# A change to a kernel

A Trainium2 kernel in raw Bass. Each change is traced through the code before it is run; then its result is given, and at the end why.

## The inputs

From the reference program:

~~~python
D_MODEL = 1024
BATCH = 1
SEQ = 512
DEPTH = 1
CHUNK = 64
N_META = 16
D_MIX = D_MODEL
HEAD_DIM = 64
LRU_WIDTH = D_MIX // 4
LRU_HEADS = LRU_WIDTH // HEAD_DIM
CONV_A = 4
LRU_C = 8.0
FOX_WIDTH = D_MIX // 2
FOX_HEADS = FOX_WIDTH // HEAD_DIM
Q_BLOCK = 128
RWKV_WIDTH = D_MIX - LRU_WIDTH - FOX_WIDTH
RWKV_HEADS = RWKV_WIDTH // HEAD_DIM
W_RANK = 64
A_RANK = 64
G_RANK = 128
V_RANK = 32
GN_EPS = 64e-5
A_COLS = 2 * LRU_WIDTH
B_COLS = 3 * FOX_WIDTH + FOX_HEADS
C_COLS = 3 * RWKV_WIDTH + W_RANK + A_RANK + G_RANK
D_IN = A_COLS + B_COLS + C_COLS
C_SPLITS = (RWKV_WIDTH, 2 * RWKV_WIDTH, 3 * RWKV_WIDTH, 3 * RWKV_WIDTH + W_RANK, 3 * RWKV_WIDTH + W_RANK + A_RANK)
D_FF = 2816
CONV_F = 3
EPS = 1e-6
DEPTH_2 = 2
GRID_W = 64
CTX_LEN = 256
A_Q_HEADS = 8
A_KV_HEADS = 2
A_GROUP = A_Q_HEADS // A_KV_HEADS
A_WINDOW = 128
A_BLOCK = 128
B_HEADS = 4
NA_ROWS = 8
NA_COLS = 16
C_CHANNELS = 256
C_CONV_WIDTH = 31
A_Q_W = A_Q_HEADS * HEAD_DIM
A_KV_W = A_KV_HEADS * HEAD_DIM
def setup_inputs(seed=0):
    out = dict(first_inputs(seed))
    for name, value in second_inputs(seed + 1).items():
        if name != "x":
            out[name + "_2"] = value
    return out
def setup_inputs(seed=0):
    import zlib
    import numpy as np
    out = dict(_drawn_inputs(seed))
    spreads = {}
    factors = {'lru_gate_a_b': 29.652,
     'lru_gate_x_b': 8.0,
     'rwkv_w_up': 8.0,
     'rwkv_ln_b': 5.088,
     'ctx_2': 7.267,
     'c_ctx_2': 2.995,
     'b_mod_2': 8.0,
     'a_sink_2': 42.024,
     'nat_bias_2': 64.0,
     'conv_b_2': 8.0,
     'conv_ln_g_2': 22.104,
     'conv_ln_b_2': 53.144}
    for name, (base, spread) in spreads.items():
        noise = np.random.default_rng([zlib.crc32(name.encode()), seed]).standard_normal(out[name].shape)
        drawn = base * np.exp(spread * noise) if base else spread * noise
        out[name] = jnp.asarray(drawn.astype(out[name].dtype))
    for name, factor in factors.items():
        out[name] = (out[name] * factor).astype(out[name].dtype)
    return out
~~~

## The kernel

This version passes the check below. Parts that the changes do not touch are left out, as marked.

~~~python
import collections
from contextlib import ExitStack
import numpy as np
import concourse.bass as bass
from concourse import mybir
F32 = mybir.dt.float32
ALU = mybir.AluOpType
ACT = mybir.ActivationFunctionType
AX = mybir.AxisListType
P = 128
D = 1024
KD = D // P
# ... lines 13 to 16 left out
HD = 64
# ... lines 18 to 22 left out
RW = 256
RW_HEADS = RW // HD
D_FF = 2816
FT = D_FF // P
CH = 16
NCH = T1 // CH
CPT = P // CH
# ... lines 30 to 48 left out
GRID_H = SEQ // GRID_W
# ... lines 50 to 55 left out
    at = NEAR_W * i - NEAR_W // 2
# ... lines 57 to 63 left out
    before = NEAR_KINDS[:NEAR_KINDS.index(i)]
    return sum(GRID_H * (b - a) for j in before for a, b in near_keys(j))
def constants():
    p = np.arange(P)
    f = np.float32
    parts = {}
    parts["ident"] = np.eye(P)
    parts["ones"] = np.ones((P, P))
    parts["fold"] = p[:, None] % 32 == np.arange(32)[None, :]
    parts["head_ones"] = (p[:, None] // HD == p[None, :] // HD)
    parts["head_mean"] = (p[:, None] % 32 // 16 == p[None, :] // HD) / 16
    parts["causal"] = np.where(p[None, :] <= p[:, None], 0, -NEG)
    same = p[:, None] // CH == p[None, :] // CH
    upper = same & (p[:, None] < p[None, :])
    upper_in = same & (p[:, None] <= p[None, :])
    lower = same & (p[:, None] > p[None, :])
# ... lines 80 to 86 stand in the diff
    parts["iota"] = np.broadcast_to(np.arange(CAP_L), (P, CAP_L))
    parts["token"] = p[:, None] + P * np.arange(NT2)[None, :]
    parts["low_half"] = (p[:, None] % HD) // CAP_C
    parts["band"] = np.concatenate([np.where(p[None, :] >= p[:, None], 0, -NEG), np.zeros((P, P + CTX)),
                                    np.where(p[None, :] <= p[:, None], 0, -NEG)], 1)
    rot = np.zeros((P, P))
    for m in range(P):
        first = (m % 32) < 16
        rot[m + 16 if first else m - 16, m] = -1.0 if first else 1.0
    parts["rot"] = rot
    n_freq = HD // 4
    inv = (f(10000.0) ** (-np.arange(n_freq, dtype=f) / f(n_freq))).astype(f)
    t = np.arange(SEQ)
# ... lines 100 to 103 left out
    parts["cos"] = np.cos(ang)
    parts["sin"] = np.sin(ang)
    masks = []
    for i, a, b in NEAR_PIECES:
        c0 = np.clip(NEAR_W * i + p % NEAR_W - NA_COLS // 2, 0, GRID_W - NA_COLS)[:, None]
        kc = np.arange(a, b)[None]
        masks.append(np.where((kc >= c0) & (kc < c0 + NA_COLS), 0, -NEG))
    parts["near_mask"] = np.concatenate(masks, 1)
    both = ("ident", "ones", "fold")
    first = [n for i, n in enumerate(parts) if i < first_only and n not in both]
    second = ["iota", "token", "low_half", "band"]
    inputs = [n for n in parts if n not in both and n not in first and n not in second]
    packed = []
    for names in (both, first, second, inputs):
        at, n = {}, 0
        for name in names:
            at[name] = (n, parts[name].shape[1])
            n += parts[name].shape[1]
        packed.append((np.ascontiguousarray(np.concatenate([np.asarray(parts[x], f) for x in names], 1)), at))
# ... lines 123 to 134 left out
    at, n = {}, 0
    for name in names:
        at[name] = n
# ... lines 138 to 160 left out
    def free(self, ins):
        ins.then_inc(self.sem, 1)
        self.n += 1
# ... lines 164 to 168 left out
class Stream:
    def __init__(self, ring, loaded, chunks, slots):
# ... lines 171 to 178 left out
        self.before, self.turn = [], []
        last = {}
        for n, s in enumerate(slots):
            self.before.append(last.get(s))
            self.turn.append(1 if s not in last else self.turn[last[s]] + 1)
# ... lines 184 to 200 left out
        for dst, src in self.ahead:
# ... lines 202 to 217 left out
def split(off, width):
    out, at = [], 0
    while at < width:
        n = min(width - at, BANK - (off + at) % BANK)
        out.append((at, n))
        at += n
    return out
def products(k, groups, evacuate, beside=None):
    nc = k.nc
    ready, free_v, free_s = k.sig["product"], k.sig["taken_v"], k.sig["taken_s"]
    places = groups[0]["places"]
    def turn(i):
        return i // 2 + 1
    with nc.Block() as block:
        @block.tensor
        def _(pe):
            for i, g in enumerate(groups):
# ... lines 235 to 250 left out
        def _(dve):
# ... lines 252 to 254 left out
            for i in range(0, len(groups), 2):
                dve.wait_ge(ready.sem, ready.of(i + 1))
                finish(steps, free_v.sem, evacuate(k, "v", i, steps))
            dve.wait_ge(free_v.sem, free_v.of((len(groups) + 1) // 2))
        @block.scalar
        def _(act):
# ... lines 261 to 263 left out
            for i in range(1, len(groups), 2):
                act.wait_ge(ready.sem, ready.of(i + 1))
                finish(steps, free_s.sem, evacuate(k, "s", i, steps))
            if len(groups) > 1:
                act.wait_ge(free_s.sem, free_s.of(len(groups) // 2))
# ... lines 269 to 271 left out
    ready.close(len(groups))
    free_v.close((len(groups) + 1) // 2)
    free_s.close(len(groups) // 2)
# ... lines 275 to 281 left out
def copy_out(k, who, out, src, scale=None, bias=None):
# ... lines 283 to 296 left out
    return nc.scalar.activation(out, src, ACT.Identity, **kw)
# ... lines 298 to 321 left out
        l, at = batch // 2, n * (batch % 2)
        dst = k.mod[:, l, at:at + n, :].rearrange("p (j b) w -> p j b w", b=2)
        src = bank[:, 2 * P:2 * P + 64].rearrange("p (b j w) -> p j b w", b=2, w=2)[:, 0:self.BATCH]
# ... lines 325 to 327 left out
def attention(k, pairs, prob, before=None):
# ... lines 329 to 334 left out
    with ExitStack() as ctx:
# ... lines 336 to 340 left out
        S = [k.psf[:, 2 * BANK * h:2 * BANK * (h + 1)] for h in range(2)]
# ... lines 342 to 346 left out
        with nc.Block() as block:
# ... lines 348 to 449 left out
            def _(act):
# ... lines 451 to 458 left out
                def copies(i):
# ... lines 460 to 464 left out
                    act.copy(probT[0:u["turn"], i % 2, 0:2 * nt, 0:u["n"]],
# ... lines 466 to 482 left out
def first_norm(k, xt, hT, dram, tables):
    nc, c1 = k.nc, k.c1
    ps = k.ps
# ... lines 486 to 492 left out
    with ExitStack() as ctx:
# ... lines 494 to 501 left out
        with nc.Block() as block:
# ... lines 503 to 518 left out
            def _(act):
# ... lines 520 to 529 left out
                for i in BY_ACT:
                    act.wait_ge(turned.sem, turned.of(2 * i + 2))
                    for j in range(4):
                        steps.free(act.activation(target(i, 1)[:, j, :], result(i, 1)[:, j, :], ACT.Identity,
# ... lines 534 to 572 left out
    for t, n, at in order:
# ... lines 574 to 579 left out
def first_block(k):
    nc = k.nc
    stream, c1 = k.stream, k.c1
    with ExitStack() as outer:
        hT = k.hT
        with ExitStack() as ctx:
            sb = k.alloc(ctx)
            OT = sb("OT", [P, 2, T1])
# ... lines 588 to 627 left out
def mixer_inputs(k, sb, hT, OT, G, bonusT, kap, bet, kti, rho, bend, kend, vv, Wend, forget):
    nc, c1, c, stream = k.nc, k.c1, k.c, k.stream
    ps = k.ps
# ... lines 631 to 649 left out
    at = 8 * T1
# ... lines 651 to 662 left out
    FORGET, FIRST_STORE = 12, 13
# ... lines 664 to 667 left out
        bank = 4 + 2 * (j % 2)
        return ps[:, bank:bank + 2, 0:HALF1]
    with nc.Block() as block:
        @block.tensor
        def _(pe):
            def project(i):
                n, j, kind, x = jobs[i]
# ... lines 675 to 679 left out
                if kind == "meta":
# ... lines 681 to 685 left out
                elif kind == "v":
# ... lines 687 to 691 left out
                else:
                    m = FOX_HEADS if kind == "forget" else P
                    lhs = (lambda c_: wf[:, c_, :]) if kind == "forget" else column_chunk(k, n, j)
                    for c_ in range(KD):
                        for h in range(2):
                            mm = pe.matmul(ps[0:m, bank + h, 0:HALF1], lhs(c_), hT[:, c_, h * HALF1:(h + 1) * HALF1],
# ... lines 698 to 701 left out
                if kind == "meta":
# ... lines 703 to 742 left out
        def _(act):
            steps = k.steps(act, "s")
            def evacuate(i):
                n, j, kind, x = jobs[i]
# ... lines 747 to 749 left out
                if kind == "mix":
                    y = act.activation(halves(pc[:, x, 1:T1 + 1]), src, ACT.Identity)
                elif kind == "xa":
                    y = act.activation(halves(xa[:, x, PAD:]), src, ACT.Identity)
                elif kind == "ya":
                    y = act.activation(halves(ya[:, x, :]), src, ACT.Gelu_apprx_tanh)
                elif kind == "forget":
                    y = act.activation(halves(f0), src[0:FOX_HEADS], ACT.Identity, bias=c1("fox_f_bias", 0)[0:FOX_HEADS])
                else:
# ... lines 759 to 762 left out
                    if kind == "meta":
                        for half in range(2):
                            b = slice(32 * half, 32 * half + N_META)
                            y = act.activation(stage[b, m % STAGES, 0:256], ps[b, bank, 0:256], ACT.Identity)
                            if half == 0:
                                steps(y)
                    elif kind == "v":
                        t = tokens[j][1]
                        y = act.activation(stage[0:t, m % STAGES, 0:256], ps[0:t, bank, 0:256], ACT.Identity)
                    else:
                        y = act.activation(halves(stage[:, m % STAGES, :]), src, ACT.Identity,
                                           scale=-HD ** -0.5 if kind == "q" else 1.0)
# ... lines 775 to 778 left out
            def store(m):
                n, j, kind, x = jobs[FIRST_STORE + m]
                if kind == "meta":
# ... lines 782 to 786 left out
                elif kind == "v":
                    t, at = tokens[j][1], SPILL_V + j * FOX_W + 256 * x
                    y = act.dma_start(k.spill[0:t, at:at + 256], stage[0:t, m % STAGES, 0:256])
                else:
                    at = (SPILL_Q if kind == "q" else SPILL_K) + x * T1
# ... lines 792 to 801 left out
            steps(act.activation(softplus[:, 1, :], softplus[:, 0, :], ACT.Identity, bias=k.one))
            act.activation(softplus[:, 2, :], softplus[:, 1, :], ACT.Ln).then_inc(logged.sem, 1)
            for i in range(len(jobs)):
# ... lines 805 to 816 left out
                elif i == 4:
                    for g in range(2):
                        read(4 + g, G[:, g, :], ACT.Identity)
# ... lines 820 to 830 left out
                elif i == FORGET:
                    act.wait_ge(forgot.sem, forgot.of(1))
                    steps(act.activation(f1, f1, ACT.Exp))
                    steps(act.activation(f2, f1, ACT.Identity, bias=k.one[0:FOX_HEADS]))
# ... lines 835 to 851 left out
        def _(dve):
            steps = k.steps(dve, "v")
            def shift(i):
# ... lines 855 to 858 left out
                steps(dve.tensor_tensor(d, pc[:, t, 0:T1], x, ALU.subtract))
# ... lines 860 to 875 left out
            dve.tensor_tensor(sg, cum[:, :, :], sg, ALU.subtract).then_inc(decays.sem, 1)
            for g in range(2):
                e = cum[:, g, CH - 1:T1:CH].unsqueeze(2).to_broadcast([P, NCH, CH])
                steps.free(dve.tensor_tensor(bend[:, g, :].rearrange("p (c t) -> p c t", t=CH), e,
                                             cum[:, g, :].rearrange("p (c t) -> p c t", t=CH), ALU.subtract))
# ... lines 881 to 893 left out
            steps(dve.tensor_copy(Wend[:, :, :], rho[:, :, CH - 1:T1:CH]))
# ... lines 895 to 933 left out
            steps(dve.tensor_tensor(f0, f0, f3, ALU.subtract))
# ... lines 935 to 970 left out
    decays.close(3)
    exps.close(4)
    for s in (squares, crossed, conved, forgot, scaled, doubled, rooted, mixed):
        s.close(1)
def delta_tiles(k, sb, OT, kap, bet, kti, rho, bend, kend, vv, Wend, modulation, decay):
    nc, c = k.nc, k.c
    ps = k.ps
    H = RW_HEADS
    NT = NTL + 1
    ns = [P] * NTL + [N_META]
    m = k.h1[:, :, :].rearrange("p a c -> p (a c)")[:, 0:5 * H * P].rearrange("p (a h t) -> p a h t", a=5, h=H)
    q = sb("pw", [P, 3, H, P])
# ... lines 983 to 990 stand in the diff
    fT = sb("fT", [P, 2, 2, CPT, HD])
    xs = sb("xs", [P, 2, 4, HD])
    made, moved, lifted, widened = (k.sig[n] for n in ("made", "moved", "lifted", "widened"))
    chained, stepped, written = (k.sig[n] for n in ("chained", "stepped", "out_taken"))
    multiplied, collected = k.sig["multiplied"], k.sig["collected"]
    MADE, CHAIN, OUT, MOD = 0, 4, 6, 7
# ... lines 997 to 1002 stand in the diff
        out = []
        def pe1(pe):
            for a, src in enumerate((kap, bend, kend, vv)):
                for g in range(2):
                    mm = pe.transpose(ps[0:n, a // 2, (a % 2) * RW + g * P:(a % 2) * RW + g * P + P], src[:, g, ts], c("ident"))
            return mm
        def tokens(e, copy, a):
            return [copy(tkn[0:n, 2 * a:2 * a + 2, :], ps[0:n, a, :].rearrange("p (a c) -> p a c", a=2))]
        out.append((pe1, lambda dve: tokens(dve, dve.tensor_copy, 0), lambda act: tokens(act, act.copy, 1)))
        def grams(kinds):
            def pe2(pe):
                for a, (l, r) in enumerate(kinds):
# ... lines 1015 to 1021 left out
        def masked(mask, dsts, bank):
            def f(dve):
                res = []
                for a, dst in enumerate(dsts):
                    for p in range(2):
                        src = ps[0:n, bank + p, a * 256:(a + 1) * 256].rearrange("p (g t) -> p g t", g=2)[:, :, 0:n]
                        mk = c(mask)[0:n, a * P:a * P + n].unsqueeze(1).to_broadcast([n, 2, n])
                        res.append(dve.tensor_tensor(m[0:n, dst, 2 * p:2 * p + 2, 0:n], src, mk, ALU.mult))
                return res
            return f
        out.append((grams(((bet, kap), (kti, kap), (bet, rho), (kti, rho))),
                    lambda dve: masked("mask_u", (0, 2), 0)(dve) + masked("mask_o", (3, 4), 2)(dve), None))
        out.append((grams(((kap, bet),)), masked("mask_l", (1,), 0), None))
        def mm4(bank, lhs, rhs):
            def f(pe):
                for h in range(H):
                    mm = pe.matmul(ps[0:n, bank, h * P:h * P + n], lhs[0:n, h, 0:n], rhs[0:n, h, 0:n], start=True, stop=True,
# ... lines 1039 to 1052 left out
        def head_cols(p, g):
            return slice(g * P + p * HD, g * P + p * HD + HD)
        def by_head(bank, col, lhs, rhs, a):
            def f(pe):
                for p in range(2):
                    for g in range(2):
                        s = head_cols(p, g)
                        mm = pe.matmul(ps[0:n, bank, col + s.start:col + s.stop], lhs[0:n, 2 * p + g, 0:n], rhs[0:n, a, s],
# ... lines 1061 to 1063 left out
        out.append((both(mm4(0, UT, U), mm4(1, U, UT)),
                    lambda dve: [dve.tensor_copy(v(U2), bank4(0)), dve.tensor_tensor(v(R), v(U), eye, ALU.add)],
                    lambda act: [act.copy(v(U2T), bank4(1))]))
        out.append((both(mm4(0, U2T, R), mm4(1, U2T, U2), mm4(2, U2, U2T)),
                    lambda dve: [dve.tensor_tensor(v(R), bank4(0), v(R), ALU.add), dve.tensor_copy(v(U), bank4(1))],
                    lambda act: [act.copy(v(UT), bank4(2))]))
        out.append((both(mm4(0, UT, R), mm4(1, U, UT)),
                    lambda dve: [dve.tensor_tensor(v(R), bank4(0), v(R), ALU.add)],
                    lambda act: [act.copy(v(U2T), bank4(1))]))
        out.append((both(mm4(0, U2T, R), by_head(1, 0, m[:, 2], tkn, 3)),
                    lambda dve: [dve.tensor_tensor(v(R), bank4(0), v(R), ALU.add)],
                    lambda act: [act.copy(w[0:n, 2, :], ps[0:n, 1, 0:RW])]))
        out.append((both(by_head(0, 0, R, tkn, 0), by_head(0, RW, R, w, 2)),
                    lambda dve: [dve.tensor_copy(w[0:n, 0:2, :], ps[0:n, 0, :].rearrange("p (a c) -> p a c", a=2))], None))
        def pe9(pe):
            for g in range(2):
                for p in range(2):
                    s, h = head_cols(p, g), 2 * p + g
                    o = ps[HD * p:HD * p + HD, 0, g * P:g * P + n]
                    pe.matmul(o, w[0:n, 0, s], m[0:n, 3, h, 0:n], start=True, stop=True, skip_group_check=True)
                    o = ps[HD * p:HD * p + HD, 1, g * P:g * P + n]
                    pe.matmul(o, tkn[0:n, 3, s], m[0:n, 4, h, 0:n], start=True, stop=False, skip_group_check=True)
                    mm = pe.matmul(o, w[0:n, 1, s], m[0:n, 3, h, 0:n], start=False, stop=True, skip_group_check=True)
            return mm
# ... lines 1088 to 1116 stand in the diff
    at = lambda t, s: S * t + s + 1
    shared = [(t, s) for t in range(NT) for s in range(S) if lists[t][s][2]]
    at_act = lambda t, s: sum(x <= (t, s) for x in shared)
    chunks = lambda t: range(CPT * t, CPT * t + ns[t] // CH) if 0 <= t < NT else ()
    slots = []
    for t in range(NT + 1):
        for s in range(S):
            link = CPT * (t - 1) + s
            slots.append((t if t < NT else None, s, link if link in chunks(t - 1) else None))
    rows = sb("rows", [P, 2 * P])
    BATCH, BATCHES = modulation.BATCH, modulation.batches
    copied, folded = k.sig["copied"], k.sig["folded"]
    with nc.Block() as block:
        @block.tensor
        def _(pe):
# ... lines 1132 to 1141 left out
            def link(i):
                t, ch = i // CPT, i % CPT
                it = t % 2
                pe.wait_ge(stepped.sem, stepped.of(i + 1))
                if ch == 0:
# ... lines 1147 to 1150 left out
                for p in range(2):
                    b = slice(HD * p, HD * p + HD)
                    for g in range(2):
                        if i + 1 < NCH:
                            mm = pe.matmul(ps[b, CHAIN + i % 2, g * HD:(g + 1) * HD], aT[b, it, g, ch, :], xs[b, g, i % 4, :],
# ... lines 1156 to 1158 left out
                for p in range(2):
                    b = slice(HD * p, HD * p + HD)
                    for g in range(2):
                        mm = pe.matmul(ps[b, OUT, g * P + ch * CH:g * P + ch * CH + CH], xs[b, g, i % 4, :],
                                       gT[b, it, g, ch * CH:ch * CH + CH], start=True, stop=True, skip_group_check=True)
                if i + 1 in (CPT * (t + 1), NCH):
# ... lines 1165 to 1183 left out
        def _(dve):
# ... lines 1185 to 1189 left out
            for n, (t, s, i) in enumerate(slots):
# ... lines 1191 to 1195 left out
                if i is not None:
                    u, ch = i // CPT, i % CPT
                    if i + 1 < NCH:
                        dve.wait_ge(chained.sem, chained.of(i + 1))
                        dve.tensor_tensor(xs[:, :, (i + 1) % 4, :], ps[:, CHAIN + i % 2, 0:2 * HD].rearrange("p (g j) -> p g j", g=2),
                                          fT[:, u % 2, :, ch, :], ALU.add).then_inc(stepped.sem, 1)
                    if i + 1 in (CPT * (u + 1), NCH):
# ... lines 1203 to 1205 left out
                                          hT_[:, u % 2, :, 0:m_], ALU.add).then_inc(written.sem, 1)
                batch, j = divmod(n, BATCH + 1)
                if batch < BATCHES and j == BATCH:
                    dve.wait_ge(folded.sem, folded.of(batch + 1))
                    modulation.collect(dve, batch, ps[:, MOD, :]).then_inc(collected.sem, 1)
            dve.wait_ge(written.sem, written.of(NT))
            dve.wait_ge(collected.sem, collected.of(BATCHES))
        @block.scalar
        def _(act):
            steps = k.steps(act, "s")
            def expand(t):
                n = ns[t]
                if t >= 1:
# ... lines 1219 to 1226 stand in the diff
            steps.tell(copied.sem)
            for n, (t, s, i) in enumerate(slots):
                if t is not None and lists[t][s][2]:
                    act.wait_ge(made.sem, made.of(at(t, s)))
                    for x in lists[t][s][2](act):
                        steps.free(x)
                    steps.tell(lifted.sem)
                batch, j = divmod(n, BATCH + 1)
                if batch < BATCHES and j == BATCH - 1:
                    act.wait_ge(multiplied.sem, multiplied.of(BATCH * (batch + 1)))
                    if batch:
                        act.wait_ge(folded.sem, folded.of(batch))
                    act.copy(rows[:, :], ps[:, MOD, 0:2 * P]).then_inc(copied.sem, 1)
# ... lines 1240 to 1261 left out
def group_norm(k, sb, OT, bonusT, G):
    nc, c, c1, ps = k.nc, k.c, k.c1, k.ps
# ... lines 1264 to 1270 left out
    with nc.Block() as block:
        @block.tensor
        def _(pe):
# ... lines 1274 to 1286 left out
            for g in range(2):
                for h in range(2):
                    b = slice(32 * (2 * g + h), 32 * (2 * g + h) + 32)
# ... lines 1290 to 1326 left out
def log1p_fix(dve, steps, z, w, lnw, tmp):
    steps(dve.tensor_scalar(tmp, w, -1.0, None, ALU.add))
    steps(dve.tensor_tensor(tmp, z, tmp, ALU.subtract))
# ... lines 1330 to 1332 left out
def forgetting(k, qT, kT, v, decay, mixT):
# ... lines 1334 to 1336 left out
        at, n = place[t]
# ... lines 1338 to 1342 left out
    for t in reversed(range(5)):
        at, n = place[t]
        width = at + n
        for hp in range(FOX_HEADS // 2):
            heads = [slice(HD * h, HD * h + HD) for h in range(2)]
            pairs.append(dict(n=n, width=width, sink=None, turn=P if t else N_META, before=None if hp else forbid(t),
                              scores=[[(0, qT[b, hp, at:at + n], kT[b, hp, 0:width])] for b in heads],
                              adds=[[(0, decay[0:n, 2 * hp + h, 0:width])] for h in range(2)],
                              tiles=[(place[s][0], slice(0, place[s][1])) for s in range(t + 1)],
# ... lines 1352 to 1357 left out
def mix_out(k, sb, mixT, OT, hT):
    nc, c, c1, ps, psf, stream = k.nc, k.c, k.c1, k.ps, k.psf, k.stream
# ... lines 1360 to 1363 left out
    lhs = lambda c_, at, n: (mixT[:, c_, at:at + n] if c_ < 6 else OT[:, c_ - 6, at:at + n])
# ... lines 1365 to 1383 left out
    with nc.Block() as block:
        @block.tensor
        def _(pe):
            def project(e):
# ... lines 1388 to 1390 left out
                for half in range(2):
                    for c_ in range(KD):
                        mm = pe.matmul(ps[0:n, bank_of(e) + half, :], lhs(c_, at, n), weights(half, c_), start=c_ == 0,
# ... lines 1394 to 1409 left out
            for half in range(2):
                for c_ in range(KD):
                    q = 32 * (c_ % 4)
                    mm = pe.matmul(ps[q:q + 32, 6 + half, :], lhs(c_, 0, 32), weights(half, c_), start=c_ < 4, stop=c_ >= 4,
# ... lines 1414 to 1432 left out
        def _(act):
# ... lines 1434 to 1439 left out
            def norm(e):
# ... lines 1441 to 1448 left out
                act.activation(un[0:n, e % 2, :], y[0:n, j, :], ACT.Identity, scale=ssq[0:n, 1, e:e + 1]).then_inc(normed.sem, 1)
            def move(e):
                at, n, j = tiles[e]
                act.wait_ge(turned.sem, turned.of(e + 1))
                for i in range(4):
                    steps.free(act.activation(hT[:, 4 + i, at:at + n], ps[:, turned_bank(e) + 1, i * P:i * P + n], ACT.Identity,
                                              scale=c1("norm_ffn_pre", 4 + i)))
                steps.tell(moved_s.sem)
            steps(act.activation(eps[:, :], k.one, ACT.Identity, scale=RMS_EPS))
            act.wait_ge(made.sem, made.of(1))
            steps.free(act.copy(part[:, :, :], ps[:, 6:8, :]))
# ... lines 1460 to 1520 left out
def feed_down(k, sb, actT):
    nc, c, ps, psf, stream = k.nc, k.c, k.ps, k.psf, k.stream
# ... lines 1523 to 1544 left out
    with nc.Block() as block:
# ... lines 1546 to 1596 left out
        def _(act):
# ... lines 1598 to 1603 left out
            def norm(t):
# ... lines 1605 to 1607 left out
                act.activation(u[:, t, :], y[:, t, :], ACT.Identity, scale=rstd[:, t:t + 1],
                               bias=shift[:, t:t + 1]).then_inc(normed.sem, 1)
            def move(t):
                act.wait_ge(turned.sem, turned.of(turns.index(t) + 1))
                w = int(t >= NTL)
                for c_ in range(4, KD):
                    steps.free(act.activation(uT[:, c_, P * t:P * t + P], ps[:, bank_of[t] + 1, (c_ - 4) * P:(c_ - 3) * P],
                                              ACT.Identity, scale=mod[:, KD + c_, w:w + 1], bias=mod[:, c_, w:w + 1]))
                steps.tell(moved_s.sem)
            steps.free(act.activation(eps[:, 0:1], k.one, ACT.Identity, scale=RMS_EPS))
            steps(act.activation(eps[:, 1:2], k.one, ACT.Identity, scale=LN_EPS))
# ... lines 1619 to 1693 left out
def feed_up(k, sb, hT, actT):
# ... lines 1695 to 1701 left out
    with nc.Block() as block:
# ... lines 1703 to 1719 left out
        def _(act):
# ... lines 1721 to 1725 left out
            for j in range(FT):
# ... lines 1727 to 1729 left out
                for gv in range(2):
                    b = 4 * (j % 2) + 2 * gv
                    steps.free(act.copy(halves(raw[:, j % 2, gv, :]), k.ps[:, b:b + 2, 0:HALF]))
# ... lines 1733 to 1774 left out
        at = {n: (const2, v) for n, v in CONSTS[2][1].items()}
        first, k.at = k.c, at
# ... lines 1777 to 1788 left out
def norm_tiles(k, nt, x, residual=None, summed=None, to_next=None, store=None, keep=None, back=None):
# ... lines 1790 to 1801 left out
    with ExitStack() as ctx:
# ... lines 1803 to 1814 left out
        with nc.Block() as block:
# ... lines 1816 to 1842 left out
            def _(dve):
# ... lines 1844 to 1868 left out
                for t in range(nt + 1):
# ... lines 1870 to 1872 left out
                    if s >= 0:
                        if first:
                            r = inverse(0, s, rooted)
                            steps(dve.scalar_tensor_tensor(x[:, s, :], sum_of(s), mv[:, 0, s, 0:1], gb[:, 0, :], ALU.subtract,
# ... lines 1877 to 1901 left out
            def _(act):
                steps = k.steps(act, "s")
                for t in range(nt + 2):
# ... lines 1905 to 1912 left out
                    if to_next and 0 <= t - 1 < nt:
                        s = t - 1
                        act.wait_ge(shifted.sem, shifted.of(s + 1))
                        act.activation(u[:, s, :], x[:, s, :], ACT.Identity, scale=rstd[:, 1, s:s + 1],
                                       bias=shift[:, s:s + 1]).then_inc(normed.sem, 1)
                    if to_next and t >= 2:
                        s = t - 2
                        act.wait_ge(made.sem, made.of(s + 1))
                        for c_ in range(KD // 2 if s >= nt - TAIL else 0, KD):
                            steps.free(act.activation(*turned_of(s, c_), ACT.Identity,
# ... lines 1923 to 1953 left out
def last_norm(k, nt, x, total, gb, placed):
    nc, sg = k.nc, k.sig
    ready, totalled, meant, rooted, normed, stored, loads = (sg[n] for n in ("product", "squared", "meant", "rooted", "normed", "stored", "load"))
    with ExitStack() as ctx:
# ... lines 1958 to 1962 left out
        with nc.Block() as block:
# ... lines 1964 to 1973 left out
            def _(act):
                steps = k.steps(act, "s")
                steps(act.activation(eps[:, :], k.one, ACT.Identity, scale=LN_EPS))
                steps(act.activation(rstd[:, 0:1], eps[:, :], ACT.Sqrt))
                for t in range(nt):
                    r = rstd[:, t:t + 1]
                    act.wait_ge(ready.sem, ready.of(t + 1))
                    act.activation(x[:, t, :], sum_of(t), ACT.Identity, accum_out=mean[:, t:t + 1]).then_inc(totalled.sem, 1)
# ... lines 1982 to 2116 left out
def project2(k, sb, uT, nq, qa, ka, qb, kb, va, vb, cin, pad, z, zt, raw, bias, vt, tmp):
    nc, c, c2, stream = k.nc, k.c, k.c2, k.stream
    ps, psf = k.ps, k.psf
# ... lines 2120 to 2128 left out
    scale = -HD ** -0.5
# ... lines 2130 to 2140 left out
    with nc.Block() as block:
        @block.tensor
        def _(pe):
            def project(i):
                n, j, dst, size, kind = jobs[i]
# ... lines 2146 to 2150 left out
                if kind == "tokens":
# ... lines 2152 to 2208 left out
        def _(act):
            steps = k.steps(act, "s")
            def evacuate(i):
                n, j, dst, size, kind = jobs[i]
                bank = 2 * (i % 2)
                act.wait_ge(ready.sem, ready.of(i + 1))
                if kind == "tokens":
                    x = act.activation(dst, ps[:, bank, 0:dst.shape[1]], ACT.Identity)
                elif kind in ("near", "near_q"):
                    half = size // 2
                    parts = []
                    for h in range(2):
                        r0, n_rows = h * half // GRID_W, min(half, SEQ - h * half) // GRID_W
                        src = ps[:, bank + h, 0:n_rows * GRID_W]
                        parts += (near_queries if kind == "near_q" else near_keys_of)(dst[:, 0:SEQ], src, r0, r0 + n_rows)
                    if size > SEQ:
                        parts.append((dst[:, SEQ:size], ps[:, bank + 1, SEQ - half:half]))
                    for out, src in parts[:-1]:
                        steps.free(act.activation(out, src, ACT.Identity, scale=scale if kind == "near_q" else 1.0))
                    steps.join()
                    x = act.activation(*parts[-1], ACT.Identity, scale=scale if kind == "near_q" else 1.0)
                else:
                    half = size // 2
                    out, src = dst[:, 0:size].rearrange("p (h t) -> p h t", h=2), ps[:, bank:bank + 2, 0:half]
                    if kind == "gate":
                        x = act.activation(out, src, ACT.Sigmoid)
                    else:
                        x = act.activation(out, src, ACT.Identity, scale=1.0 if kind is None else kind)
# ... lines 2237 to 2252 left out
        def _(dve):
# ... lines 2254 to 2290 left out
            for t in range(ntq):
                steps.free(dve.tensor_scalar(zt[:, t, :], zp[:, t, :], mv[:, t, 0:1], rstd[:, t:t + 1], ALU.subtract, ALU.mult))
# ... lines 2293 to 2301 left out
            for _, lo, hi in NEAR_PIECES:
# ... lines 2303 to 2305 left out
                steps.free(dve.tensor_tensor(out, mask, src, ALU.subtract))
# ... lines 2307 to 2330 left out
def mixers(k, sb, ntq, qa, ka, qb, kb, va, vb, mixT, bias, prob):
# ... lines 2332 to 2335 left out
    tile = lambda w: slice(P * w, P * w + P)
    ctx = slice(SEQ, T2)
# ... lines 2338 to 2340 left out
    for t in range(ntq):
        if t < NTL:
            w0, w1 = max(0, t - 1), min(NTL - 1, t + 1)
            near = slice(P * w0, P * (t + 1))
            pieces, order = [near, ctx], list(range(w0, t + 1)) + [NTL, NTL + 1]
            if w1 > t:
                pieces.append(tile(w1))
                order.append(w1)
# ... lines 2349 to 2352 left out
        tiles = [(P * i, slice(0, P)) for i in range(len(order))]
        starts = [sum(x.stop - x.start for x in pieces[:i]) for i in range(len(pieces))]
        heads = [slice(HD * h, HD * h + HD) for h in range(2)]
        for g in range(4):
            pairs.append(dict(n=P, width=width, sink=nsink[:, :, g], turn=P, tiles=tiles,
# ... lines 2358 to 2360 left out
        for hp in range(2):
            mine = lambda i, h: vb[:, i, P * hp + HD * h:P * hp + HD * h + HD]
            if t >= NTL:
                pairs.append(dict(n=P, width=CTX, sink=None, turn=P, tiles=[(0, slice(0, P)), (P, slice(0, P))],
# ... lines 2365 to 2367 left out
            wide = [GRID_H * (hi - lo) for lo, hi in near_keys(t)]
            edge = {0: slice(0, HD), NTL: slice(HD, P)}
            keys = [(t + i, edge.get(t + i, slice(0, P))) for i in range(2)]
            lo, near = near_place(t), sum(wide)
            pieces = [(at, slice(P * (m % NTL) + x.start, P * (m % NTL) + x.stop)) for at, (m, x) in zip((0, wide[0]), keys)]
            if pieces[0][1].stop == pieces[1][1].start:
                pieces = [(0, slice(pieces[0][1].start, pieces[1][1].stop))]
            pieces.append((near, ctx))
            tiles = [(0, keys[0][1]), (near - P, keys[1][1])] + [(near + P * i, slice(0, P)) for i in range(2)]
            values = [[mine(m % NTL, h)[x] for m, x in keys] + [mine(NTL + i, h) for i in range(2)] for h in range(2)]
            pairs.append(dict(n=P, width=near + CTX, sink=None, turn=P, tiles=tiles, values=values,
# ... lines 2379 to 2382 left out
def project_out(k, mixT, z, ntq):
    chunks = [k.stream.take() for _ in range(N_OUT2)]
    ready = k.sig["product"]
    def products_(pe, t, half, bank):
# ... lines 2387 to 2393 left out
        for c_ in range(KD):
            w = k.stream.slot(pair[c_ // 4]).rearrange("p (k c) -> p k c", k=4)
            lhs = mixT[:, c_, P * t:P * t + P] if c_ < 6 else z[:, c_ - 6, conv_column(t):conv_column(t) + P]
            mm = pe.matmul(bank, lhs, w[:, c_ % 4, :], start=c_ == 0, stop=c_ == KD - 1)
# ... lines 2398 to 2400 left out
def experts(k, sb, l, x, mod, ntq, moe, u, uT):
    nc, c, c2 = k.nc, k.c, k.c2
    ps, psf = k.ps, k.psf
# ... lines 2404 to 2454 left out
    with nc.Block() as block:
        @block.tensor
        def _(pe):
            def listing(n, m, at, lhs, lo, tiles, cols, first=0):
                for t in range(tiles):
                    mm = pe.matmul(ps[first:first + m, MISC + 1, at:at + cols], lhs(t), table[:, lo + t, n, 3 - cols:3],
# ... lines 2461 to 2482 left out
            def turn_latents(n):
# ... lines 2484 to 2486 left out
                for ch in range(KD):
                    mm = pe.transpose(psf[:, MISC * BANK + ch * P:MISC * BANK + (ch + 1) * P], rows[:, 0, ch * P:(ch + 1) * P],
                                      c("ident"))
                mm.then_inc(xs_turned.sem, 1)
            def turn_context(n):
                for ch in range(KD):
                    mm = pe.transpose(ps[:, CU, ch * HD:(ch + 1) * HD], rows[0:HD, 1, ch * P:(ch + 1) * P],
                                      c("ident")[0:HD, 0:HD])
                mm.then_inc(xs_turned.sem, 1)
            def gather(n):
                pe.wait_ge(choice.sem, choice.of(n + 1))
                for ch in range(KD):
                    for t in range(NTL):
                        mm = pe.matmul(psf[:, UB * BANK + ch * P:UB * BANK + (ch + 1) * P], u[:, t, ch * P:(ch + 1) * P],
# ... lines 2501 to 2603 left out
        def _(dve):
# ... lines 2605 to 2636 left out
            def take_sources(n):
# ... lines 2638 to 2644 left out
                for par in range(2):
                    b = slice(HD * par, HD * par + HD)
                    steps.free(dve.tensor_copy(gates[b, n, 0:1], got[b, par:par + 1]))
                steps.tell(indexed.sem)
            def take_targets(n):
# ... lines 2650 to 2654 left out
                for par in range(2):
                    b = slice(HD * par, HD * par + HD)
                    steps.free(dve.tensor_copy(gates[b, n, 1:2], got[b, 5 + par:6 + par]))
                steps.tell(weighed.sem)
            def modulate(n):
                dve.wait_ge(xs_turned.sem, xs_turned.of(PARTS * n + 1))
                for ch in range(KD):
                    at = MISC * BANK + ch * P
                    steps.free(dve.tensor_scalar(xsL[:, ch, :, :].rearrange("p a s -> p (a s)"), psf[:, at:at + P],
                                                 mod[:, 4 * KD + ch, 0:1], mod[:, 3 * KD + ch, 0:1], ALU.mult, ALU.add))
# ... lines 2665 to 2725 left out
        def _(act):
            steps = k.steps(act, "s")
            def modulate(n):
                dst, m, part, bank = (xsC, HD, 1, CU) if G else (xsL, P, 0, UB)
                act.wait_ge(xs_turned.sem, xs_turned.of(PARTS * (n + 1)))
                for ch in range(KD):
                    at = bank * BANK + ch * m
                    steps.free(act.activation(dst[:, ch, :, :].rearrange("p a s -> p (a s)"), psf[:, at:at + m], ACT.Identity,
                                              scale=mod[:, 4 * KD + ch, part:part + 1], bias=mod[:, 3 * KD + ch, part:part + 1]))
                steps.tell(xs_.sem)
            modulate(0)
            for n in range(PAIRS):
# ... lines 2738 to 2741 left out
                if not G or n == LAST:
                    act.wait_ge(gtr.sem, gtr.of(1 if G else n + 1))
                    steps.free(act.copy(gtL[:, gate_place(n), :, :], ps[:, MISC, :].rearrange("p (t q) -> p t q", t=NTL)))
                    if C:
                        steps.free(act.copy(gtC[:, :, :, :], ps[:, MISC + 1, :].rearrange("p (t h q) -> p t h q", t=2, h=2)))
                    steps.tell(gts.sem)
                act.wait_ge(htr.sem, htr.of(PARTS * n + 1))
                act.copy(htL[:, :, :], psf[:, GB * BANK:(GB + 2) * BANK].rearrange("p (k s) -> p k s", k=KD)).then_inc(hts.sem, 1)
                if C:
                    act.wait_ge(htr.sem, htr.of(PARTS * n + 2))
                    act.copy(htC[:, :, :], ps[:, CG, :].rearrange("p (k s) -> p k s", k=4)).then_inc(hts.sem, 1)
# ... lines 2753 to 2756 left out
        if G:
            @block.gpsimd
            def _(pool):
# ... lines 2760 to 2767 left out
                def sum_up(n):
                    for par in range(2):
                        b = slice(HD * par, HD * par + HD)
# ... lines 2771 to 2817 left out
def route(k, sb, spare, uT, aff, pos, ntq, x, mod, moe, growL, growC):
    nc, c, c2 = k.nc, k.c, k.c2
    made, moved, low = k.sig["made"], k.sig["moved"], k.sig["low"]
    ps = k.ps
    nx = sb("nx", [P, NT2])
    BOTH = 32 + N_EXP if ntq > NTL else N_EXP
    affT, work, one = (x[0:BOTH, 0:SEQ] for x in spare[0:3])
    best = sb("best", [BOTH, 8])
    places = [(t, slice(0, N_EXP), P * t) for t in range(NTL)] + [(t, slice(32, BOTH), P * (t - NTL)) for t in range(NTL, ntq)]
    diag = spare[3][:, :].rearrange("p (i a q) -> p i a q", i=2, a=4)
# ... lines 2828 to 2835 left out
    halved, part = k.sig["halved"], spare[4]
    half = ntq * P // 2
    with nc.Block() as block:
# ... lines 2839 to 2869 left out
        def _(act):
            steps = k.steps(act, "s")
            def gate_row(i):
# ... lines 2873 to 2875 left out
                for q in range(4):
                    g = 5 * KD + 4 * h + q
                    steps.free(act.activation(diag[:, i % 2, q, :], c("ident"), ACT.Identity, scale=mod[:, g, w:w + 1]))
# ... lines 2879 to 2881 left out
            act.copy(part[:, 0:half], ps[:, 0, 0:half]).then_inc(halved.sem, 1)
# ... lines 2883 to 2888 left out
            for i in range(len(row_jobs)):
                act.wait_ge(row_made.sem, row_made.of(i + 1))
                dst, src = row_of(i)
                if row_jobs[i][0] == 0:
                    steps.free(act.copy(dst, src))
                else:
                    for q in range(CAP_C * row_jobs[i][1], P, 2 * CAP_C):
                        steps.free(act.copy(dst[q:q + CAP_C, :], src[q:q + CAP_C, :]))
            act.wait_ge(made.sem, made.of(2))
            for t in range(ntq):
                steps.free(act.activation(moe[:, t, :], x[:, t, :], ACT.Identity, scale=ALPHA))
            steps.join()
        @block.vector
        def _(dve):
# ... lines 2903 to 2914 left out
            steps.free(dve.tensor_tensor(A, lg, b, ALU.subtract))
# ... lines 2916 to 2957 left out
    at = RING + sum(LENT[:l])
    return list(range(at, at + LENT[l]))
def slot_order(count, whole, moe_at):
# ... lines 2961 to 2963 left out
    for n in range(whole, count):
        for l, at in enumerate(moe_at):
# ... lines 2966 to 2969 left out
        slots.append(turn[0])
        turn.rotate(-1)
    return slots
def parts_of(*sizes):
    out, at = [], 0
    for n in sizes:
        out.append(slice(at, at + n))
        at += n + -n % 8
    return out
def program(nc, dram, out):
    k = Kernel()
    k.nc, k.dram, k.out = nc, dram, out
    with ExitStack() as ctx:
# ... lines 2983 to 2991 left out
        k.ps = ctx.enter_context(nc.psum_tensor("ps", [P, 8, BANK], F32))
# ... lines 2993 to 2995 left out
        def steps(eng, who):
            done[who].eng = eng
            return done[who]
        k.steps = steps
# ... lines 3000 to 3005 left out
        for l in range(LAYERS):
            chunks += w2[l * LAYER_CHUNKS:(l + 1) * LAYER_CHUNKS]
            k.moe_at.append(len(chunks))
# ... lines 3009 to 3027 left out
        both = sb("both", [P, max(hT.stop, tokens.stop)])
# ... lines 3029 to 3033 left out
        at = {**{n: (const, x) for n, x in CONSTS[0][1].items()}, **{n: (const1, x) for n, x in CONSTS[1][1].items()}}
# ... lines 3035 to 3064 left out
def lay_out(i):
# ... lines 3066 to 3095 left out
    order = np.arange(A_WIDTH).reshape(2, 4, HD).transpose(1, 0, 2).reshape(-1)
    w2, cols2, rows2 = [], [], []
    for l in range(LAYERS):
# ... lines 3099 to 3102 left out
        w2.append(np.concatenate([column_chunks(w_in2)[[0, 1, 2, 3, 4, 5, 7, 6]], row_chunks(w_out2)]))
# ... lines 3104 to 3107 left out
        cols2.append(np.concatenate([cc[n] for n in COLS2], 1))
        rows2.append(np.stack([a[n][l] for n in ("ln1_g_2", "ln1_b_2", "ln2_g_2", "ln2_b_2")]))
    rq, cq = np.arange(P) // NEAR_W, np.arange(P) % NEAR_W
    pieces = []
    for i, lo, hi in NEAR_PIECES:
        dr = np.arange(GRID_H)[None] - rq[:, None] + GRID_H - 1
        dc = np.clip(np.arange(lo, hi)[None] - NEAR_W * i - cq[:, None], 1 - NA_COLS, NA_COLS - 1) + NA_COLS - 1
# ... lines 3115 to 3117 left out
    sent.update(w2=np.concatenate(w2), w_mod=np.concatenate([column_chunks(w) for w in a["w_mod_2"]]), cols2=np.stack(cols2), rows2=np.stack(rows2), bias=bias,
                ctx=a["ctx_2"][0].reshape(2, P, D).transpose(1, 0, 2),
                w_exp=expert_chunks(a["w_gate_2"], a["w_up_2"], a["w_down_2"]))
# ... lines 3121 to 3134 left out
~~~

## The check

Each version is built for the chip and then run in the instruction-level simulator with its race detector on. The run must end, and the outputs must be finite and agree with the reference within bounds. A version can fail by a data race, a semaphore race, a deadlock, NaN or inf, wrong values, a read of memory that it has not written, or a refusal by the build. The simulator fills memory that was never written with NaN and refuses most reads of bytes that still belong to an earlier tile.

## Change 1, to the kernel above

~~~diff
--- before.py
+++ after.py
@@ -80,7 +80,7 @@
     parts["mask_u"] = np.concatenate([-1.0 * upper, 1.0 * upper], 1)
     parts["mask_o"] = np.concatenate([-1.0 * upper_in, 1.0 * upper_in], 1)
     parts["mask_l"] = -1.0 * lower
-    parts["chunk_of"] = (p[:, None] // CH == np.arange(CPT)[None, :])
+    parts["side"] = (p[:, None] // CH % 2 == np.arange(2)[None, :])
     parts["eye_head"] = (p[:, None] % HD == np.arange(HD)[None, :])
     parts["scan_keep"] = np.broadcast_to(np.arange(T1) % CH != 0, (P, T1))
     first_only = len(parts)
@@ -983,8 +983,9 @@
     tkn = sb("tok", [P, 4, RW])
     w = sb("tk", [P, 3, RW])
     spare = k.stream.ring[:, RING // 2:RING, :].rearrange("p s c -> p (s c)")
-    n_ex, n_a = 3 * CPT * RW, 2 * 2 * CPT * HD
-    ex = spare[:, 0:n_ex].rearrange("p (a c h) -> p a c h", a=3, c=CPT)
+    n_ex, n_a = 3 * 2 * RW, 2 * 2 * CPT * HD
+    ex = spare[:, 0:n_ex].rearrange("p (a c h) -> p a c h", a=3, c=2)
+    PAIR = 2 * CH
     aT = spare[:, n_ex:n_ex + n_a].rearrange("p (n g c j) -> p n g c j", n=2, g=2, c=CPT)
     gT = sb("gT", [P, 2, 2, P])
     hT_ = sb("hT_", [P, 2, 2, P])
@@ -997,6 +998,7 @@
     def steps_of(t):
         n, it = ns[t], t % 2
         nc_ = n // CH
+        groups, sides = -(-n // PAIR), min(nc_, 2)
         ts = slice(P * t, P * t + n)
         def hp(x, g, p):
             return x[HD * p:HD * p + HD, g, ts]
@@ -1088,29 +1090,33 @@
         both_g = lambda bank: ps[:, bank, 0:2 * P].rearrange("p (g t) -> p g t", g=2)[:, :, 0:n]
         def dv9(dve):
             return [dve.tensor_tensor(gT[:, it, :, 0:n], both_g(0), rho[:, :, ts], ALU.add)] + [
-                dve.tensor_scalar(ex[0:n, 2, ch, :], w[0:n, 1, :], c("chunk_of")[0:n, ch:ch + 1], -1.0, ALU.mult, ALU.mult)
-                for ch in range(nc_)]
+                dve.tensor_scalar(ex[0:n, 2, x, :], w[0:n, 1, :], c("side")[0:n, x:x + 1], -1.0, ALU.mult, ALU.mult)
+                for x in range(sides)]
         out.append((pe9, dv9, lambda act: [act.copy(hT_[:, it, :, 0:n], both_g(1))]))
         def pe10(pe):
+            wide = sides * HD
             for g in range(2):
-                for p in range(2):
-                    s = head_cols(p, g)
-                    o = ps[HD * p:HD * p + HD, g, 0:nc_ * HD]
-                    pe.matmul(o, w[0:n, 0, s], ex[0:n, 0, 0:nc_, s], start=True, stop=True, skip_group_check=True)
-                    o = ps[HD * p:HD * p + HD, 2 + g, 0:nc_ * HD]
-                    pe.matmul(o, tkn[0:n, 2, s], ex[0:n, 1, 0:nc_, s], start=True, stop=False, skip_group_check=True)
-                    mm = pe.matmul(o, tkn[0:n, 1, s], ex[0:n, 2, 0:nc_, s], start=False, stop=True, skip_group_check=True)
+                for lhs, kind, at, start, stop in ((w[:, 0], 0, g, True, True), (tkn[:, 2], 1, 2 + g, True, False),
+                                                   (tkn[:, 1], 2, 2 + g, False, True)):
+                    for p in range(2):
+                        s = head_cols(p, g)
+                        for r in range(groups):
+                            b = slice(PAIR * r, min(PAIR * r + PAIR, n))
+                            mm = pe.matmul(ps[HD * p:HD * p + HD, r, P * at:P * at + wide], lhs[b, s], ex[b, kind, 0:sides, s],
+                                           start=start, stop=stop, skip_group_check=True)
             return mm
-        by_chunk = lambda bank: ps[:, bank, 0:nc_ * HD].rearrange("p (c j) -> p c j", j=HD)
+        by_pair = lambda at: ps[:, 0:groups, P * at:P * at + sides * HD]
+        pairs_of = lambda x: x.rearrange("p (r c) j -> p r (c j)", c=sides)
         def dv10(dve):
             steps = k.v_steps
             for g in range(2):
                 d_ = Wend[:, g, CPT * t:CPT * t + nc_].unsqueeze(2).to_broadcast([P, nc_, HD])
                 e_ = c("eye_head").unsqueeze(1).to_broadcast([P, nc_, HD])
-                steps(dve.tensor_tensor(aT[:, it, g, 0:nc_, :], d_, e_, ALU.mult))
-                steps.free(dve.tensor_tensor(aT[:, it, g, 0:nc_, :], aT[:, it, g, 0:nc_, :], by_chunk(g), ALU.subtract))
+                a_ = aT[:, it, g, 0:nc_, :]
+                steps(dve.tensor_tensor(a_, d_, e_, ALU.mult))
+                steps.free(dve.tensor_tensor(pairs_of(a_), pairs_of(a_), by_pair(g), ALU.subtract))
             return []
-        out.append((pe10, dv10, lambda act: [act.copy(fT[:, it, g, 0:nc_, :], by_chunk(2 + g)) for g in range(2)]))
+        out.append((pe10, dv10, lambda act: [act.copy(pairs_of(fT[:, it, g, 0:nc_, :]), by_pair(2 + g)) for g in range(2)]))
         return out
     lists = [steps_of(t) for t in range(NT)]
     S = len(lists[0])
@@ -1219,8 +1225,8 @@
                     act.wait_ge(made.sem, made.of(at(t - 1, S - 1)))
                 act.wait_ge(moved.sem, moved.of(at(t, 0)))
                 for a, src in enumerate((tkn[0:n, 1, :], tkn[0:n, 3, :])):
-                    for ch in range(n // CH):
-                        steps.free(act.activation(ex[0:n, a, ch, :], src, ACT.Identity, scale=c("chunk_of")[0:n, ch:ch + 1]))
+                    for x in range(min(n // CH, 2)):
+                        steps.free(act.activation(ex[0:n, a, x, :], src, ACT.Identity, scale=c("side")[0:n, x:x + 1]))
                 steps.tell(widened.sem)
             act.wait_ge(stepped.sem, stepped.of(1))
             steps.free(act.activation(k.cond[:, :, :], k.cond[:, :, :], ACT.Silu))
~~~

### Trace

1. The diff, hunk by hunk.
- Hunk 1: constant `chunk_of` [P, 8] becomes `side` [P, 2], the parity of the chunk `p // 16`. Later offsets in the packed constants move with the `at` table.
- Hunk 2: `ex` shrinks from [P,3,8,256] to [P,3,2,256]; `n_ex` goes from 6144 to 1536; `aT` moves down in `spare`; `PAIR = 32`.
- Hunk 3: `groups, sides` per tile.
- Hunk 4: `dv9` writes `ex[:, 2, x]`; `pe10` becomes K=32 row-tile matmuls, bank `r`, columns `P*at`; `dv10` and the ACT copy read through `by_pair` and `pairs_of`.
- Hunk 5: `expand` writes `ex[:, a, x]` for x < 2. No semaphore line changes.

2. Sizes. `ns = [128]*4 + [16]`. For n=128: `nc_`=8, `groups`=4, `sides`=2, `wide`=128. For n=16: `nc_`=1, `groups`=1, `sides`=1, `wide`=64, `b = slice(0,16)`. `aT` lies at 1536..3584 of `spare`, inside the earlier range 0..8192 and disjoint from `ex`. The allocation only shrinks.

3. Is `ex` written before it is read? `expand` writes `ex[0:n, 0..1, 0..sides-1]` under `widened`; `dv9` writes `ex[0:n, 2, 0..sides-1]` one step before `pe10`. `pe10` reads `ex[b, kind, 0:sides, s]` with `b` inside `0:n`. Every read element has a writer in the same tile. The PE waits on `moved` and `widened` stand in lines left out; the writers and readers are the same steps as before.

4. Arithmetic. Group r covers tokens 32r..32r+31, which are chunks 2r and 2r+1; `side` keeps 16 rows for x=0 and the other 16 for x=1. The output at bank r, columns `P*at + 64x + j`, is chunk 2r+x. `pairs_of` maps chunk index `(r c)` to `r, (c j)`, so chunk 2r+x lands at the matching place; c has stride 64 and j count 64, so the merge is contiguous. For n=16, shapes are [P,1,64] on both sides. The indexing agrees.

5. Operand legality in `pe10`. `lhs[b, s]` is [32, 64] starting at partition 0, 32, 64 or 96, and `ex[b, ...]` starts at the same partition. The output starts at partition 0 or 64, with 128 fp32 columns in one bank. The Trainium skill, "TensorE: Matmul & The Clock Gate", states that tile positions are 0/32/64/96, taken from the operands' start partitions; these fit. Different row tiles go to different banks (bank = r), and the same row tile writes the same bank each time. No two row tiles share a bank inside `pe10`. The preceding `pe9` with full rows is separated by the `dv9` wait.

6. Accumulation bits. In bank r, partitions 64p..64p+63, the order is: at=g with start and stop; at=2+g with start; at=2+g without start. For g=0: columns 0..127 start, columns 256..383 start (clears the bank's bits on those two quadrants, sets its own), then columns 256..383 accumulate. Between the last two, the other start matmuls go to other banks or to the other p, which is a different pair of quadrants. For g=1 the starts clear bits but not data, so columns 0..127 and 256..383 keep their values, and columns 384..511 accumulate correctly. No open group is cut by a foreign start.

7. Readers of the result. Before the change, `dv10` read banks 0 and 1 (`by_chunk(g)`) and the ACT lambda read banks 2 and 3 (`by_chunk(2 + g)`). After it, `by_pair = lambda at: ps[:, 0:groups, P * at:P * at + sides * HD]`. For t=0, DVE reads banks 0..3, all 128 partitions, columns 0..127 (g=0) and 128..255 (g=1). ACT reads banks 0..3, all 128 partitions, columns 256..383 and 384..511. For t=4 both read bank 0: DVE at columns 0..63 and 128..191, ACT at 256..319 and 384..447. Both engines now touch the same banks and quadrants, at disjoint columns.

8. Does anything order these two readers? The ACT loop is printed: `act.wait_ge(made.sem, made.of(at(t, s)))`, then the copies, then `steps.tell(lifted.sem)`. Its only wait for this step is on `made`, the PE's signal. For t=0, s=S-1, ACT starts its copies as soon as `pe10` ends. The DVE lines for the step (1191 to 1195) are left out and the diff does not touch them. The printed steps that pair a DVE and an ACT evacuation all use separate banks: banks 0 and 1 in `tokens`, `bank4(0)` against `bank4(1)`, `bank4(0)` and `bank4(1)` against `bank4(2)`, `bank4(0)` against `ps[0:n, 1, 0:RW]`, `both_g(0)` against `both_g(1)`. The changed step is the first printed one in which they share a bank, and the diff adds no wait to either engine. ACT does not wait on `moved` of this step, and no printed line makes DVE wait on `lifted` before `dv10`.

9. Is a read against a read at disjoint columns a fault? The Trainium skill, "PSUM — Partial Sum Buffer", states that two different engines on one bank and 32-partition quadrant at once raise `PSUM_COLLISION`, a ScalarE read with a VectorE read included, and whether they touch the same bytes or disjoint columns. The guard must be by bank and quadrant, not by address. In `dv10` the first instruction, `steps(dve.tensor_tensor(a_, d_, e_, ALU.mult))`, touches only SBUF and delays the PSUM read by one short op. That is timing, not order: the ACT copy of 512 elements per partition for g=0, followed by the one for g=1, overlaps the DVE subtracts. The suspicion holds: an unordered DVE and ACT access to banks 0..3, at the last step of tile t=0 and again in every later tile.

10. Remaining places. The in-place subtract uses the identical pattern `pairs_of(a_)` as input and output, with one PSUM input only. `steps(...)` before it carries the same-engine wait as before. Banks 4, 5, 6 and 7 (`CHAIN`, `OUT`, `MOD`) are untouched, since r is at most 3. `link` reads `aT[b, it, g, ch, :]` under the same name and shape. `fT` writes cover the same elements `0:nc_`. The semaphore counts `at` and `at_act` do not change, because the number of steps and of ACT lambdas is the same; no new cycle appears.

11. Weighing. Shapes, first writes, values and accumulation bits close in steps 2 to 6, and the tile positions are legal by the cited page. One fault remains: DVE's `by_pair(g)` and ACT's `by_pair(2 + g)` read the same banks and quadrants with no printed wait between them. The missing order does not depend on the schedule, and it is met at the final step of the first tile. The forecast is a PSUM bank conflict, reported as a data race.

Verdict before the run: it fails with a data race (chance of passing: 25 in 100).

### Result

The version failed with a data race.

~~~text
PsumBankConflict: PSUM bank conflict (core 0): DVE READ(ps) and the earlier Activation READ(ps) both use PSUM bank 0, partitions 0-31, and nothing orders them: the earlier instruction is Activation instruction #110 and engine DVE is only synchronized with Activation instructions through #108.
Prior Instruction I-2985 : ACT TensorCopy out=[dt.float32@fT_25_set+512:[[2048, 128], [1, 512]]] in=[dt.float32@ps_set+384:[[4096, 128], [512, 4], [1, 128]]]  update:S[steps_s]++1
Current Instruction I-2629 : DVE TensorTensor wait:S[steps_v]>=99 out=[dt.float32@ring_1_set+9728:[[16384, 128], [1, 512]]] in=[dt.float32@ring_1_set+9728:[[16384, 128], [1, 512]], dt.float32@ps_set:[[4096, 128], [512, 4], [1, 128]]] op=AluOpType.subtract  update:S[steps_v]++1
~~~

## Trying a fix

Steps 7 to 9 found this. Activation #110 is the `fT` copy from offset 384, `by_pair(3)`; the DVE subtract reads `by_pair(0)` in the same bank 0. DVE's knowledge ends at #108, so `dv10` needs `lifted` for this step.

~~~diff
--- before.py
+++ after.py
@@ -1109,4 +1109,5 @@
         pairs_of = lambda x: x.rearrange("p (r c) j -> p r (c j)", c=sides)
         def dv10(dve):
+            dve.wait_ge(lifted.sem, lifted.of(at_act(t, S - 1)))
             steps = k.v_steps
             for g in range(2):
~~~

`lifted` is told after both ACT copies, and `at_act(t, S - 1)` counts that step, so both subtracts follow both copies on every tile. ACT needs only `made` for this step, so no cycle shows in the printed lines; `at_act` and `S` exist before `dv10` runs. The risks are the left-out PE waits and an uncounted use of `lifted`. Both look small, since the counter has one increment per ACT step. Chance of passing: 88 in 100.

The patched version passed the check.

The run confirms that a DVE wait on `lifted` closes the unordered reads, and the check found no second fault or deadlock behind it; the patched version was not run on a chip. The patch cures the fault. It gives up the overlap of the two evacuations in this step, and holds back the SBUF-only multiply as well, which needs no such order. That `lifted` rises once per ACT step was likely from the printed loop: the body of `tell` is left out.

## Why change 1 failed

The deciding rule comes from the Trainium skill, "PSUM — Partial Sum Buffer": two engines on one bank and quadrant at once collide, read against read and at disjoint columns included. In the passing kernel the protection was the bank split, `by_chunk(g)` in banks 0..1 and `by_chunk(2 + g)` in banks 2..3. A chip would be harmed too when the two reads overlap in time: that page reports `PSUM_COLLISION` and mostly wrong data for colliding readers (not run).

The trace in hindsight. Steps 7 to 9 decided it and hold: both readers on banks 0..3 at disjoint columns, no added wait, and the rule by bank and quadrant. Step 8 rested in part on left-out DVE lines, and the message settled that doubt.

Steps 3 and 5 rested on unprinted PE waits; the pass of the patched version, which leaves those lines alone, bears them out, as it does the values and accumulation of steps 4 and 6. Step 9's overlap in time was a guess; the checker needs only the missing order. The message does not name the tile; t=0 is likely.

To carry over. When a change re-lays matmul outputs in PSUM in a step that VectorE and ScalarE both evacuate after the same TensorE signal, list the banks and quadrants that each engine reads. Disjoint columns of one bank do not keep them apart; separate banks or quadrants, or a wait between the engines, do. The same holds for any two of TensorE, VectorE and ScalarE, for writes as well as reads.
